# A change to a kernel

A Trainium2 kernel in Tile for eight cores. Each change is traced through the code before it is run; then its result is given, and at the end why.

## The reference

~~~python
import jax, jax.numpy as jnp
from jax import lax
import numpy as np
D_MODEL = 4096
BATCH = 1
SEQ = 256
DEPTH = 1
MEM_LEN = 256
HEAD_DIM = 128
DIL_GROUPS = ((128, 1), (512, 4), (2048, 16))
ATTN_WIDTH = 3 * D_MODEL // 8
CONV_WIDTH = 3 * D_MODEL // 8
XATTN_WIDTH = D_MODEL // 4
MIX_WIDTH = ATTN_WIDTH + CONV_WIDTH + XATTN_WIDTH
N_ATTN_HEADS = ATTN_WIDTH // HEAD_DIM
HEADS_PER_DIL = N_ATTN_HEADS // len(DIL_GROUPS)
N_XATTN_HEADS = 4
XATTN_HEAD_DIM = XATTN_WIDTH // N_XATTN_HEADS
CONV_K = 3
IN_COLS = 4 * ATTN_WIDTH + 4 * CONV_WIDTH + 2 * XATTN_WIDTH
BLOCK = 128
ROPE_THETA = 10000.0
EPS = 1e-6
NEG_INF = -1e30
kernel_name = "hybrid_dilated_conv_memory_layer"
def rms_norm(x, g):
    x32 = x.astype(jnp.float32)
    y = x32 * lax.rsqrt(jnp.mean(x32 * x32, axis=-1, keepdims=True) + EPS)
    return (y * g.astype(jnp.float32)).astype(x.dtype)
def rope(x, pos):
    half = x.shape[-1] // 2
    inv = 1.0 / (ROPE_THETA ** (jnp.arange(half, dtype=jnp.float32) / half))
    ang = pos.astype(jnp.float32)[:, None] * inv[None, :]
    cos = jnp.cos(ang)[:, None, :]
    sin = jnp.sin(ang)[:, None, :]
    x32 = x.astype(jnp.float32)
    x1, x2 = x32[..., :half], x32[..., half:]
    return jnp.concatenate([x1 * cos - x2 * sin, x2 * cos + x1 * sin], axis=-1).astype(x.dtype)
def dilated_window_attention(q, k, v, window, dilation):
    b, s, h, dh = q.shape
    steps = window // dilation
    L = s // dilation
    nb = -(-L // BLOCK)
    Lp = nb * BLOCK
    bd = b * dilation
    def to_sub(t):
        t = t.reshape(b, L, dilation, h, dh).transpose(0, 2, 1, 3, 4).reshape(bd, L, h, dh)
        return jnp.pad(t, ((0, 0), (0, Lp - L), (0, 0), (0, 0)))
    def band(t):
        tp = jnp.pad(t, ((0, 0), (BLOCK, 0), (0, 0), (0, 0))).reshape(bd, nb + 1, BLOCK, h, dh)
        return jnp.concatenate([tp[:, :-1], tp[:, 1:]], axis=2)
    qb = to_sub(q).reshape(bd, nb, BLOCK, h, dh)
    kb = band(to_sub(k))
    vb = band(to_sub(v))
    scores = jnp.einsum('znqhd,znkhd->znhqk', qb, kb,
                        preferred_element_type=jnp.float32) * (dh ** -0.5)
    qi = jnp.arange(BLOCK)[:, None]
    kk = jnp.arange(2 * BLOCK)[None, :]
    dist = qi + BLOCK - kk
    key_pos = (jnp.arange(nb)[:, None, None] - 1) * BLOCK + kk[None]
    valid = (dist >= 0) & (dist <= steps) & (key_pos >= 0)
    scores = jnp.where(valid[None, :, None], scores, NEG_INF)
    lse = jax.nn.logsumexp(scores, axis=-1)
    p = jnp.exp(scores - lse[..., None])
    out = jnp.einsum('znhqk,znkhd->znqhd', p.astype(v.dtype), vb)
    out = out.reshape(b, dilation, Lp, h, dh)[:, :, :L].transpose(0, 2, 1, 3, 4).reshape(b, s, h, dh)
    lse = lse.transpose(0, 1, 3, 2).reshape(b, dilation, Lp, h)[:, :, :L]
    lse = lse.transpose(0, 2, 1, 3).reshape(b, s, h)
    return out, lse
def short_conv(u, w):
    s = u.shape[1]
    up = jnp.pad(u, ((0, 0), (CONV_K - 1, 0), (0, 0)))
    y = up[:, 0:s] * w[0]
    for j in range(1, CONV_K):
        y = y + up[:, j:j + s] * w[j]
    return y
def memory_cross_attention(q, mk, mv):
    scores = jnp.einsum('bshd,bmhd->bhsm', q, mk,
                        preferred_element_type=jnp.float32) * (q.shape[-1] ** -0.5)
    p = jax.nn.softmax(scores, axis=-1)
    return jnp.einsum('bhsm,bmhd->bshd', p.astype(mv.dtype), mv)
def setup_float32(seed: int = 0) -> dict:
    key = jax.random.key(0)
    ks = jax.random.split(key, 10)
    f32 = jnp.float32
    x = jax.random.normal(ks[0], (BATCH, SEQ, D_MODEL), f32)
    mem = jax.random.normal(ks[1], (BATCH, MEM_LEN, D_MODEL), f32)
    pre_norm = 1.0 + 0.05 * jax.random.normal(ks[2], (DEPTH, D_MODEL), f32)
    w_in = jax.random.normal(ks[3], (DEPTH, D_MODEL, IN_COLS), f32) * D_MODEL ** -0.5
    conv_w = jax.random.normal(ks[4], (DEPTH, CONV_K, CONV_WIDTH), f32) * CONV_K ** -0.5
    mem_norm = 1.0 + 0.05 * jax.random.normal(ks[5], (DEPTH, D_MODEL), f32)
    w_mem_kv = jax.random.normal(ks[6], (DEPTH, D_MODEL, 2 * XATTN_WIDTH), f32) * D_MODEL ** -0.5
    w_out = jax.random.normal(ks[7], (DEPTH, MIX_WIDTH, D_MODEL), f32) * MIX_WIDTH ** -0.5
    post_norm = 1.0 + 0.05 * jax.random.normal(ks[8], (DEPTH, D_MODEL), f32)
    return {"x": x, "mem": mem, "pre_norm": pre_norm, "w_in": w_in, "conv_w": conv_w,
            "mem_norm": mem_norm, "w_mem_kv": w_mem_kv, "w_out": w_out,
            "post_norm": post_norm}
def reference_float32(x, mem, pre_norm, w_in, conv_w, mem_norm, w_mem_kv, w_out, post_norm):
    b, s, _ = x.shape
    m_len = mem.shape[1]
    pos = jnp.arange(s)
    mem_pos = jnp.arange(m_len)
    sizes = (ATTN_WIDTH,) * 4 + (CONV_WIDTH,) * 4 + (XATTN_WIDTH,) * 2
    split_pts = [int(c) for c in np.cumsum(sizes)[:-1]]
    for layer in range(DEPTH):
        h = rms_norm(x, pre_norm[layer])
        proj = h @ w_in[layer]
        q_a, k_a, v_a, z_a, u_c, b_c, c_c, z_c, q_x, z_x = jnp.split(proj, split_pts, axis=-1)
        q_a = rope(q_a.reshape(b, s, N_ATTN_HEADS, HEAD_DIM), pos)
        k_a = rope(k_a.reshape(b, s, N_ATTN_HEADS, HEAD_DIM), pos)
        v_a = v_a.reshape(b, s, N_ATTN_HEADS, HEAD_DIM)
        outs, lses = [], []
        for g, (window, dil) in enumerate(DIL_GROUPS):
            sl = slice(g * HEADS_PER_DIL, (g + 1) * HEADS_PER_DIL)
            o, l = dilated_window_attention(q_a[:, :, sl], k_a[:, :, sl], v_a[:, :, sl], window, dil)
            outs.append(o)
            lses.append(l)
        o = jnp.stack(outs, axis=2)
        alpha = jax.nn.softmax(jnp.stack(lses, axis=2), axis=2)
        y_attn = (o * alpha[..., None].astype(o.dtype)).reshape(b, s, ATTN_WIDTH)
        y_attn = y_attn * jax.nn.silu(z_a)
        y_conv = b_c * short_conv(c_c * u_c, conv_w[layer]) * jax.nn.silu(z_c)
        mkv = rms_norm(mem, mem_norm[layer]) @ w_mem_kv[layer]
        mk, mv = jnp.split(mkv, 2, axis=-1)
        mk = rope(mk.reshape(b, m_len, N_XATTN_HEADS, XATTN_HEAD_DIM), mem_pos)
        mv = mv.reshape(b, m_len, N_XATTN_HEADS, XATTN_HEAD_DIM)
        qx = rope(q_x.reshape(b, s, N_XATTN_HEADS, XATTN_HEAD_DIM), pos + m_len)
        y_x = memory_cross_attention(qx, mk, mv).reshape(b, s, XATTN_WIDTH) * jax.nn.silu(z_x)
        y = jnp.concatenate([y_attn, y_conv, y_x], axis=-1) @ w_out[layer]
        x = x + rms_norm(y, post_norm[layer])
    return x
_drawn_inputs = setup_float32
def setup_float32(seed=0):
    import zlib
    import numpy as np
    out = dict(_drawn_inputs(seed))
    spreads = {}
    factors = {'mem_norm': 8.0}
    for name, (base, spread) in spreads.items():
        noise = np.random.default_rng([zlib.crc32(name.encode()), seed]).standard_normal(out[name].shape)
        drawn = base * np.exp(spread * noise) if base else spread * noise
        out[name] = __import__('jax').numpy.asarray(drawn.astype(out[name].dtype))
    for name, factor in factors.items():
        out[name] = (out[name] * factor).astype(out[name].dtype)
    return out
def setup_inputs():
    return {k: jnp.asarray(v).astype(jnp.bfloat16) for k, v in setup_float32(0).items()}
def reference(**inputs):
    out = reference_float32(**{k: v.astype(jnp.float32) for k, v in inputs.items()})
    return jax.tree.map(lambda v: v.astype(jnp.bfloat16), out)
~~~

## The kernel

This version passes the check below. Parts that the changes do not touch are left out, as marked.

~~~python
from contextlib import ExitStack
import ml_dtypes
import numpy as np
import concourse.bass as bass
from concourse import mybir
from concourse.libnrt import (
    PhysicalAddress,
    get_dma_mask_from_physical,
    logical_to_physical_core_id,
)
BF = mybir.dt.bfloat16
F32 = mybir.dt.float32
F16 = mybir.dt.float16
ALU = mybir.AluOpType
ACTF = mybir.ActivationFunctionType
AX = mybir.AxisListType
POOL = mybir.EngineType.Pool
EPS = 1e-6
D = 4096
S = 256
DEPTH_A = 5
DEPTH_B = 4
DEPTH_C = 3
KT = 32
def input_shard_spec():
    chip = ("core_a", "core_b", "hbm")
    return {
        "w_out": (None, None, chip),
        "post_norm": (None, chip),
        "mem": (None, None, chip),
        "mem_norm": (None, chip),
    }
def _rope_tables():
    def cs(half, pos):
        inv = 1.0 / (10000.0 ** (np.arange(half, dtype=np.float64) / half))
        ang = inv[:, None] * np.asarray(pos, np.float64)[None, :]
        return np.cos(ang), np.sin(ang)
# ... lines 38 to 43 left out
    one, zero = np.ones((128, S)), np.zeros((128, S))
# ... lines 45 to 51 left out
def _masks():
    out = np.zeros((2, 128, 3, S), np.float32)
    j = np.arange(S)[None, :]
    for h in range(2):
        i = np.arange(128)[:, None] + 128 * h
        for g, dil in enumerate((1, 4, 16)):
            d = i - j
            ok = (d >= 0) & (d % dil == 0) & (d // dil <= 128)
            out[h, :, g, :] = np.where(ok, 0.0, -1e30)
    return out.reshape(2, 128, 3 * S)
# ... lines 62 to 73 left out
def _split_engines(masks, counts):
    taken, got = 0, []
    for mask, n in zip(masks, counts):
        free = [e for e in range(16) if mask >> e & 1 and not taken >> e & 1][:n]
        assert len(free) == n, (masks, counts)
        m = sum(1 << e for e in free)
        taken |= m
        got.append(m)
    return got
def kernel(tc, ins, outs):
# ... lines 84 to 89 left out
    conv_w = ins["conv_w"][0]
# ... lines 91 to 95 left out
    rope_d = nc.inline_tensor(_rope_tables(), name="rope_tabs")
# ... lines 97 to 105 left out
    def core_idx(eng):
        pid = eng.partition_id()
        return eng.snap(pid // 2), eng.snap(pid // 4), eng.snap(pid % 4), eng.snap(pid % 2)
    with ExitStack() as es:
        consts = es.enter_context(tc.sbuf_pool(name="consts", bufs=1))
        wpool = es.enter_context(tc.sbuf_pool(name="wts", bufs=10))
        big = es.enter_context(tc.sbuf_pool(name="big", bufs=1))
        work = es.enter_context(tc.sbuf_pool(name="work", bufs=2))
        one = es.enter_context(tc.sbuf_pool(name="one", bufs=1))
        psum = es.enter_context(tc.psum_pool(name="ps", bufs=6))
        psum_t = es.enter_context(tc.psum_pool(name="pst", bufs=2))
        can1 = one.tile([128, 2816], BF, name="can1")
        can2 = one.tile([128, 2, 2, 2, 128], BF, name="can2")
        ySall = one.tile([128, 8, 3, 128], BF, name="ySall")
        yXall = one.tile([128, 8, 2, 128], BF, name="yXall")
        can3 = one.tile([128, 2, 258], BF, name="can3")
        can4 = one.tile([128, 258], BF, name="can4")
        yTall = one.tile([128, 8, 2, 128], BF, name="yTall")
        yHall = one.tile([128, 8, 128], BF, name="yHall")
        mTall = big.tile([128, 8, 1028], BF, name="mTall", tag="mT")
        ces = ExitStack()
        cc = ces.enter_context(
            tc.collective(
                replica_groups=groups,
                shared_outs=[t[:] for t in (can1, can2, can3, can4, ySall, yXall, yTall, yHall, mTall)],
                sems=9,
            )
        )
        gam = consts.tile([64, 128], BF, name="gam")
        nc.vector.memset(gam[:], 0.0)
        ident = consts.tile([128, 128], BF, name="ident")
# ... lines 137 to 139 left out
        j_s, s_s, m_s, h_s = core_idx(nc.sync)
        j_a, s_a, m_a, h_a = core_idx(nc.scalar)
        gcv = consts.tile([16, 128], BF, name="gcv")
        nc.vector.memset(gcv[:], 0.0)
        xn = [big.tile([128, D], BF, name="xn%d" % t) for t in range(2)]
        mn = one.tile([128, 2, 512], BF, name="mn", tag="mn")
        loads = []
        def load(dst, src, depth):
            ins_ = nc.sync.dma_start(out=dst, in_=src)
            if len(loads) >= depth:
                tc.add_manual_dep(
                    ins_.ins, loads[-depth].ins.name,
                    mybir.DependencyInfo(mybir.DependencyClass.Sync, mybir.DependencyReason.DATA),
                    reason="bounded queue",
                )
            loads.append(ins_)
        m_v = mem.rearrange("(t p) d -> p t d", p=128)
        wa = w_in[:, 0:6144].rearrange("(kt p) (m g s c) -> p kt m g s c", p=128, m=4, g=3, s=2)
        wx = w_in[:, 12288:14336].rearrange("(kt p) (q s b c) -> p kt q s b c", p=128, q=2, s=2, b=2)
        wm = w_mkv.rearrange("(kt p) (q s b c) -> p kt q s b c", p=128, q=2, s=2, b=2)
        wc = w_in[:, 6144:12288].rearrange("(kt p) (s c) -> p kt s c", p=128, s=4)
        wo = w_out.rearrange("(kt p) c -> p kt c", p=128)
        mq_s = nc.sync.snap(m_s // 2)
        identf = consts.tile([128, 128], F32, name="identf")
        tab = consts.tile([128, 6, S], F32, name="rope")
        tab16 = consts.tile([128, 6, S], F16, name="rope16")
        mask = consts.tile([128, 3 * S], BF, name="mask")
        gpost = consts.tile([128, 512], BF, name="gpost")
        def load_x(c):
            for t in range(2):
                load(
                    xn[t][:, c * 512 : (c + 1) * 512],
                    x[t * 128 : (t + 1) * 128, c * 512 : (c + 1) * 512],
                    DEPTH_A,
                )
        w1 = []
        load_x(0)
        for c in range(8):
            w = wpool.tile([128, 4, 1024], BF, name="w")
            ks = slice(4 * c, 4 * c + 4)
            for g in range(3):
                load(
                    w[:, :, g * 256 : (g + 1) * 256],
                    wa[:, ks, bass.ds(m_s, 1), g, bass.ds(s_s, 1), :].rearrange(
                        "p k o i d -> p k (o i d)"
                    ), DEPTH_A)
                if g == (1 if c == 0 else 0) and c < 7:
                    load_x(c + 1)
            load(
                w[:, :, 768:1024],
                wx[
                    :, ks, bass.ds(mq_s, 1), bass.ds(s_s, 1), bass.ds(h_s, 1), :
                ].rearrange("p k o i b d -> p k (o i b d)"), DEPTH_A)
            w1.append(w)
            if c == 3:
                load(mn[:], m_v, DEPTH_A)
            if c == 5:
                load(identf[:], identf_d[:, :], DEPTH_A)
                load(
                    tab16[:], rope_d[bass.ds(m_s, 1)].rearrange("o t p s -> p (o t) s"), DEPTH_A)
                for t in range(3):
                    load(
                        gcv[5 * t : 5 * t + 3, :], conv_w[:, bass.ds(j_s * 384 + t * 128, 128)], DEPTH_A)
        load(
            mask[:], mask_d[bass.ds(h_s, 1)].rearrange("o p s -> p (o s)"), DEPTH_A)
        w2 = []
        for c in range(2):
            w = wpool.tile([128, 16, 256], BF, name="w")
            for e in range(4):
                ks = slice(16 * c + 4 * e, 16 * c + 4 * e + 4)
                load(
                    w[:, 4 * e : 4 * e + 4],
                    wm[
                        :, ks, bass.ds(1 - mq_s, 1), bass.ds(s_s, 1), bass.ds(h_s, 1), :
                    ].rearrange("p k o i b d -> p k (o i b d)"), DEPTH_B)
            w2.append(w)
        w3 = []
        k0 = 0
        while k0 < KT:
            n = min(5, KT - k0)
            w = wpool.tile([128, n, 2, 384], BF, name="w")
            for ka, kb in ((0, 3), (3, 5)) if n > 3 else ((0, n),):
                for q in range(2):
                    load(
                        w[:, ka:kb, q, :],
                        wc[
                            :, k0 + ka : k0 + kb, bass.ds(2 * q + h_s, 1),
                            bass.ds(j_s * 384, 384),
                        ].rearrange("p k o c -> p k (o c)"),
                        DEPTH_B,
                    )
            w3.append(w)
            k0 += n
        sel = consts.tile([128, 2], F32, name="sel")
        load(sel[:], sel_d[bass.ds(h_s, 1)].rearrange("o p s -> p (o s)"), DEPTH_B)
        load(gpost[:], post[0:1, :].partition_broadcast(128), DEPTH_B)
        w5 = []
        cv = w_out[1536:3072].rearrange("(j t p) c -> p j t c", t=3, p=128)
        rows = [
            (wo[:, 0:4, :], wo[:, 4:8, :]),
            (wo[:, 8:12, :], wo[:, 24:28, :]),
            (wo[:, 28:32, :], cv[:, :, 2, :]),
            (cv[:, :, 0, :], cv[:, :, 1, :]),
        ]
        for pair in rows:
            w = wpool.tile([128, 8, 512], BF, name="w")
            for e in range(4):
                load(
                    w[:, 2 * e : 2 * e + 2],
                    pair[e // 2][:, 2 * (e % 2) : 2 * (e % 2) + 2, :],
                    DEPTH_C,
                )
            w5.append(w)
        wz = consts.tile([128, 256], BF, name="wz")
        nc.vector.memset(wz[:], 0.0)
        wps = psum_t.tile([128, 256], F32, name="tp")
        for n in range(14):
            nc.tensor.matmul(wps[:], lhsT=wz[:, 0:128], rhs=wz[:], start=True, stop=True)
        gps = psum_t.tile([128, 64], BF, name="tp")
        nc.tensor.transpose(gps[:], gam[:], ident[0:64, 0:64])
        gT = consts.tile([128, 64], F32, name="gT")
        nc.vector.tensor_copy(gT[:], gps[:])
        xT = big.tile([128, KT, S], BF, name="xT")
        def transpose_in(src, c0, dst, g, split=False):
            tp = psum_t.tile([128, 4, S], BF, name="tp")
            for k in range(4):
                for t in range(2):
                    col = c0 + k * 128
                    nc.tensor.transpose(
                        tp[:, k, t * 128 : (t + 1) * 128], src(t)[:, col : col + 128], ident[:]
                    )
# ... lines 271 to 286 left out
        acc1 = [psum.tile([128, 2, S], F32, name="acc") for _ in range(4)]
        def x_in(c):
            transpose_in(lambda t: xn[t], c * 512, xT[:, 4 * c : 4 * c + 4, :], gT[:, 4 * c : 4 * c + 4], c == 0)
        def share_mem():
            mmsg = one.tile([128, 1028], BF, name="mmsg", tag="sc")
            transpose_in(lambda t: mn[:, t], 0, mmsg[:, 0:1024].rearrange("p (k s) -> p k s", k=4), gT[:, 32:36])
            ms = one.tile([128, 2], F32, name="ms")
            for t in range(2):
                junk = one.tile([128, 1024], BF, name="junk", tag="ctz")
                nc.scalar.activation(
                    junk[:, 0:512], mn[:, t, :], ACTF.Square, accum_out=ms[:, t : t + 1]
                )
            nc.vector.tensor_copy(mmsg[:, 1024:1026], ms[:])
            nc.vector.tensor_tensor(
                out=mmsg[:, 1026:1028], in0=ms[:], in1=mmsg[:, 1024:1026], op=ALU.subtract
            )
            inc = cc.remote_dma_broadcast_einops(
                mTall[:], mmsg[:], remote_sem=cc.sems[0], repeat="R p s -> S p R s"
            )
            cc.wait_inc(cc.sems[0], inc, acquire=[mTall[:]])
        def rstd_bcast(ss, nm):
            v = one.tile([128, 2], F32, name=nm + "v")
            nc.vector.tensor_scalar(v[:], ss[:], 1.0 / D, EPS, op0=ALU.mult, op1=ALU.add)
            nc.scalar.activation(v[:], v[:], ACTF.Sqrt)
            r = one.tile([128, 2], F32, name=nm + "r")
            nc.vector.reciprocal(r[:], v[:])
            bps = psum_t.tile([128, S], F32, name="tp")
            rb = one.tile([128, 2, 128], F32, name="rb")
            nc.vector.tensor_copy(rb[:], r[:].unsqueeze(2).to_broadcast([128, 2, 128]))
            for t in range(2):
                nc.tensor.matmul(
                    bps[:, t * 128 : (t + 1) * 128], lhsT=rb[:, t], rhs=identf[:],
                    start=True, stop=True,
                )
            rbc = one.tile([128, S], F32, name=nm + "rbc")
            nc.vector.tensor_copy(rbc[:], bps[:])
            return rbc
        xsp = one.tile([128, 2, 8], F32, name="xsp")
        def x_sq(c):
            for t in range(2):
                junk = one.tile([128, 1024], BF, name="junk", tag="ctz")
                nc.scalar.activation(
                    junk[:, 0:512], xn[t][:, c * 512 : (c + 1) * 512], ACTF.Square,
                    accum_out=xsp[:, t, c : c + 1],
                )
        x_in(0)
        for c in range(8):
# ... lines 334 to 336 left out
            if c == 7:
                xss = one.tile([128, 2], F32, name="xss")
                nc.vector.tensor_reduce(xss[:], xsp[:], axis=AX.X, op=ALU.add)
                rx = rstd_bcast(xss, "x")
                for q in range(4):
                    nc.gpsimd.tensor_tensor(
                        out=tab[:, q, :], in0=tab16[:, q, :], in1=rx[:], op=ALU.mult
                    )
            steps = [(k, u) for k in range(4) for u in range(8)]
            if c in (0, 7):
                steps = [(k, 2 * v + e) for v in range(4) for k in range(4) for e in range(2)]
            for n_, (k, u) in enumerate(steps):
                kk = 4 * c + k
                nc.tensor.matmul(
                    acc1[u // 2][:, u % 2, :],
                    lhsT=w1[c][:, k, u * 128 : (u + 1) * 128],
                    rhs=xT[:, kk, :],
                    start=(kk == 0 and u % 2 == 0),
                    stop=(kk == KT - 1),
                    skip_group_check=True,
                )
            if c == 4:
                share_mem()
        mss = one.tile([128, 2], F32, name="mss")
        nc.vector.tensor_reduce(
            mss[:],
            mTall[:, :, 1024:1028].rearrange("p r (a t) -> p t r a", t=2),
            axis=AX.XY,
            op=ALU.add,
        )
        rm = rstd_bcast(mss, "m")
        for q in range(4, 6):
            nc.gpsimd.tensor_tensor(out=tab[:, q, :], in0=tab16[:, q, :], in1=rm[:], op=ALU.mult)
        mR = one.tile([128, 2, 2, 3, 128], BF, name="mR")
        mX = one.tile([128, 2, 2, 128], BF, name="mX")
        def th(ap):
            return ap.rearrange("p (t s) -> p t s", t=2)
        def acc(u):
            return acc1[u // 2][:, u % 2, :]
        for g in range(3):
            t1 = work.tile([128, 2, S], F32, name="t1")
            t2 = work.tile([128, 2, S], F32, name="t2")
            def tb(q, lo, hi):
                return tab[lo:hi, q, :].unsqueeze(1).to_broadcast([hi - lo, 2, S])
            nc.vector.tensor_tensor(out=t1[:], in0=acc1[g][:], in1=tb(0, 0, 128), op=ALU.mult)
            nc.vector.tensor_tensor(
                out=t2[0:64], in0=acc1[g][64:128], in1=tb(1, 0, 64), op=ALU.mult
            )
            nc.vector.tensor_tensor(
                out=t2[64:128], in0=acc1[g][0:64], in1=tb(1, 64, 128), op=ALU.mult
            )
            for a in range(2):
                nc.gpsimd.tensor_tensor(
                    out=mR[:, a, :, g, :], in0=th(t1[:, a]), in1=th(t2[:, a]), op=ALU.add
                )
        def rope_pair(a0, a1, cos, sin, outs_):
            for o, (p, q, op) in enumerate(((a0, a1, ALU.subtract), (a1, a0, ALU.add))):
                t1 = work.tile([128, 2, S], F32, name="t1")
                t2 = work.tile([128, 2, S], F32, name="t2")
                nc.vector.tensor_tensor(out=t1[:, 0], in0=p, in1=cos, op=ALU.mult)
                nc.vector.tensor_tensor(out=t2[:, 0], in0=q, in1=sin, op=ALU.mult)
                nc.vector.tensor_tensor(out=outs_[o], in0=th(t1[:, 0]), in1=th(t2[:, 0]), op=op)
        rope_pair(
            acc(6), acc(7), tab[:, 2, :], tab[:, 3, :], [mX[:, :, 0, :], mX[:, :, 1, :]]
        )
        def group_exchange(dst_tile, moves, recv):
            for arm in tc.SwitchCoreId([POOL], n=256):
                r, tgt = _arm_targets(arm)
                lst = moves(r % 4)
                ms = _split_engines([tgt[q][1] for q, *_ in lst], [n for *_, n in lst])
                cc.remote_dma_fused(
                    [
                        bass.RemoteDMATransfer(
                            dma_engine_mask=m,
                            srcs=[s_],
                            dsts=[
                                bass.Dst(
                                    d_, rid=tgt[q][0].rid, pnc=tgt[q][0].pnc, write_sem=recv.sem
                                )
                            ],
                            alu_op=bass.HOSTGEN_ALU_COPY,
                        )
                        for (q, d_, s_, _), m in zip(lst, ms)
                    ]
                )
            cc.wait_inc(recv, 16, acquire=[dst_tile[:]])
        cQ, cK, cV = can1[:, 0:384], can1[:, 384:1152], can1[:, 1152:1920]
        cZ, cQX, cZX = can1[:, 1920:2304], can1[:, 2304:2560], can1[:, 2560:2816]
        def f2(ap):
            return ap.rearrange("p a b -> p (a b)")
        def f3(ap):
            return ap.rearrange("p a b c -> p (a b c)")
        def moves1(m):
            lst = []
            for q in range(4):
                a, h = divmod(q, 2)
                if m in (1, 2):
                    lst.append((q, cK if m == 1 else cV, f3(mR[:, a]), 3))
                else:
                    lst.append((q, cQ if m == 0 else cZ, f2(mR[:, a, h]), 3))
            for h in range(2):
                lst.append((2 * (m % 2) + h, cQX if m < 2 else cZX, f2(mX[:, h]), 2))
            return lst
        group_exchange(can1, moves1, cc.sems[1])
        acc2 = psum.tile([128, 2, S], F32, name="acc")
        for kk in range(KT):
            for u in range(2):
                nc.tensor.matmul(
                    acc2[:, u, :],
                    lhsT=w2[kk // 16][:, kk % 16, u * 128 : (u + 1) * 128],
                    rhs=mTall[:, kk // 4, (kk % 4) * S : (kk % 4 + 1) * S],
                    start=(kk == 0 and u == 0),
                    stop=(kk == KT - 1),
                    skip_group_check=True,
                )
        mM = one.tile([128, 2, 2, 128], BF, name="mM", tag="mn")
        rope_pair(
            acc2[:, 0, :], acc2[:, 1, :], tab[:, 4, :], tab[:, 5, :],
            [mM[:, :, 0, :], mM[:, :, 1, :]],
        )
        def moves2(m):
            d_ = f3(can2[:, 1 - m // 2])
            return [(2 * (m % 2) + h, d_, f3(mM[:]), 8) for h in range(2)]
        group_exchange(can2, moves2, cc.sems[2])
        yS = one.tile([128, 3, 128], BF, name="yS")
        yX = one.tile([128, 2, 128], BF, name="yX")
        def softmax(sc_ap, n, scale, nm):
            nmx = one.tile([128, 1], F32, name=nm + "nmx")
            nc.vector.tensor_reduce(nmx[:], sc_ap, axis=AX.X, op=ALU.max, negate=True)
            if scale != 1.0:
                nc.vector.tensor_scalar(nmx[:], nmx[:], scale, None, op0=ALU.mult)
            p = one.tile([128, n], BF, name=nm + "p")
            ssum = one.tile([128, 1], F32, name=nm + "sum")
            nc.scalar.activation(
                p[:], sc_ap, ACTF.Exp, bias=nmx[:], scale=scale, accum_out=ssum[:]
            )
            rs = one.tile([128, 1], F32, name=nm + "rs")
            nc.vector.reciprocal(rs[:], ssum[:])
            dg = one.tile([128, 128], BF, name=nm + "dg")
            nc.vector.tensor_scalar(dg[:], ident[:], rs[:], None, op0=ALU.mult)
            return p, dg
        att = {}
        def self_scores():
# ... lines 480 to 482 left out
            sc = one.tile([128, 3, S], F32, name="sc", tag="sc")
            sps0 = psum.tile([128, 2, S], F32, name="acc")
            sps1 = psum.tile([128, 2, S], F32, name="acc")
            sps = [sps0[:, 0, :], sps0[:, 1, :], sps1[:, 0, :]]
            for g in range(3):
                for t in range(2):
                    nc.tensor.matmul(
                        sps[g][:, t * 128 : (t + 1) * 128], lhsT=q3[:, g, :], rhs=k4[:, t, g, :],
                        start=True, stop=True, skip_group_check=True,
                    )
            mask3 = mask[:].rearrange("p (g s) -> p g s", g=3)
# ... lines 494 to 499 left out
            vps = psum_t.tile([128, 6, 128], BF, name="tp")
# ... lines 501 to 503 left out
            vt = one.tile([128, 6, 128], BF, name="vt")
            nc.vector.tensor_copy(vt[:], vps[:])
            att.update(p=p, dg=dg, vt=vt)
        def self_probs():
            p, dg = att["p"], att["dg"]
            pT = one.tile([128, 6, 128], BF, name="pT")
            for half in range(2):
                pps = psum.tile([128, 3, 128], F32, name="acc")
# ... lines 512 to 518 left out
            zz = one.tile([128, 5, 128], F32, name="zz")
# ... lines 520 to 530 left out
        def self_out():
            vt, pT, zz = att["vt"], att["pT"], att["zz"]
            ops = psum.tile([128, 3, 128], F32, name="acc")
# ... lines 534 to 545 left out
            )
            cc.wait_inc(cc.sems[3], inc, acquire=[ySall[:]])
        def mem_scores():
            mk = can2[:, 0]
            mv = can2[:, 1]
            qx = cQX.rearrange("p (u s) -> p u s", u=2)
            xps = psum.tile([128, S], F32, name="acc")
            for t in range(2):
                for u in range(2):
                    nc.tensor.matmul(
                        xps[:, t * 128 : (t + 1) * 128], lhsT=qx[:, u, :], rhs=mk[:, t, u, :],
                        start=(u == 0), stop=(u == 1), skip_group_check=True,
                    )
            px, dgx = softmax(xps[:], S, 256.0**-0.5, "x")
            mvps = psum_t.tile([128, 4, 128], BF, name="tp")
            for t in range(2):
                for u in range(2):
                    nc.tensor.transpose(mvps[:, t * 2 + u, :], mv[:, t, u, :], ident[:])
            mvt = one.tile([128, 4, 128], BF, name="mvt")
            nc.vector.tensor_copy(mvt[:], mvps[:])
            att.update(px=px, dgx=dgx, mvt=mvt)
        def mem_probs():
            px, dgx = att["px"], att["dgx"]
            pxps = psum.tile([128, 2, 128], F32, name="acc")
            for t in range(2):
                nc.tensor.matmul(
                    pxps[:, t, :], lhsT=px[:, t * 128 : (t + 1) * 128], rhs=dgx[:],
                    start=True, stop=True, skip_group_check=True,
                )
            pxT = one.tile([128, 2, 128], BF, name="pxT")
            nc.scalar.copy(pxT[:], pxps[:])
            att.update(pxT=pxT)
        def mem_out():
            mvt, pxT, zz = att["mvt"], att["pxT"], att["zz"]
            oxps = psum.tile([128, 2, 128], F32, name="acc")
            for u in range(2):
                for t in range(2):
                    nc.tensor.matmul(
                        oxps[:, u, :], lhsT=mvt[:, t * 2 + u, :], rhs=pxT[:, t, :],
                        start=(t == 0), stop=(t == 1), skip_group_check=True,
                    )
            nc.vector.scalar_tensor_tensor(
                out=yX[:], in0=oxps[:], scalar=0.5, in1=zz[:, 3:5, :],
                op0=ALU.mult, op1=ALU.mult,
            )
            inc = cc.remote_dma_broadcast_einops(
                yXall[:], yX[:], remote_sem=cc.sems[4], repeat="R p j s -> S p R j s"
            )
            cc.wait_inc(cc.sems[4], inc, acquire=[yXall[:]])
        def conv_half(a0, a1, n, nm):
            rb_ = rx[:].unsqueeze(1).to_broadcast([128, n, S])
            bz = one.tile([128, n, S], F32, name="cbz")
            nc.vector.tensor_tensor(out=bz[:], in0=a1, in1=rb_, op=ALU.mult)
            tz = one.tile([128, n, S], F32, name="ctz", tag="ctz")
            nc.scalar.activation(tz[:], bz[:], ACTF.Tanh, scale=0.5)
            nc.gpsimd.tensor_tensor(out=bz[:], in0=bz[:], in1=rb_, op=ALU.mult)
            nc.vector.tensor_scalar(
                tz[:], tz[:], sel[:, 1:2], sel[:, 0:1], op0=ALU.mult, op1=ALU.add
            )
            nc.vector.tensor_tensor(out=bz[:], in0=bz[:], in1=tz[:], op=ALU.mult)
            pr = one.tile([128, n, 2 + S], BF, name=nm + "pr")
            nc.vector.memset(pr[:, :, 0:2], 0.0)
            nc.vector.tensor_tensor(out=pr[:, :, 2 : 2 + S], in0=a0, in1=bz[:], op=ALU.mult)
            return pr
        def conv_moves(pr, dst, n):
            def moves(m):
                h = m % 2
                lst = []
                for q in range(2):
                    for t in range(n):
                        lst.append(
                            (m - h + q, dst[t][:, 0:130], pr[:, t, 128 * q : 128 * q + 130], 8 // n)
                            if h == 0
                            else (
                                m - h + q, dst[t][:, 130:258],
                                pr[:, t, 2 + 128 * q : 130 + 128 * q], 8 // n,
                            )
                        )
                return lst
            return moves
        def conv_y(src, ts, y):
            for src_, t, y_ in zip(src, ts, y):
                cwt = gcT[:, 5 * t : 5 * t + 3]
                tmp = work.tile([128, 128], F32, name="ccv")
                nc.vector.tensor_scalar(tmp[:], src_[:, 0:128], cwt[:, 0:1], None, op0=ALU.mult)
                for j in (1, 2):
                    nc.vector.scalar_tensor_tensor(
                        out=tmp[:], in0=src_[:, j : j + 128], scalar=cwt[:, j : j + 1], in1=tmp[:],
                        op0=ALU.mult, op1=ALU.add,
                    )
                nc.vector.tensor_tensor(out=y_, in0=tmp[:], in1=src_[:, 130:258], op=ALU.mult)
        gps = psum_t.tile([128, 16], BF, name="tp")
        nc.tensor.transpose(gps[:], gcv[:], ident[0:16, 0:16])
        gcT = consts.tile([128, 16], F32, name="gcT")
        nc.vector.tensor_copy(gcT[:], gps[:])
        acc3 = [psum.tile([128, 2, S], F32, name="acc") for _ in range(2)]
        hooks = {14: self_scores, 22: mem_scores, 26: self_probs, 29: self_out}
        for kk in range(KT):
            if kk in hooks:
                hooks[kk]()
            for q in range(2):
                for t in range(2):
                    nc.tensor.matmul(
                        acc3[q][:, t, :],
                        lhsT=w3[kk // 5][:, kk % 5, q, t * 128 : (t + 1) * 128],
                        rhs=xT[:, kk, :],
                        start=(kk == 0 and t == 0),
                        stop=(kk == KT - 1),
                        skip_group_check=True,
                    )
        prT = conv_half(acc3[0][:], acc3[1][:], 2, "T")
        dT = [can3[:, t] for t in range(2)]
        group_exchange(can3, conv_moves(prT, dT, 2), cc.sems[7])
        yT = one.tile([128, 2, 128], BF, name="yT")
        conv_y(dT, (0, 1), [yT[:, t] for t in range(2)])
        inc = cc.remote_dma_broadcast_einops(
            yTall[:], yT[:], remote_sem=cc.sems[5], repeat="R p t s -> S p R t s"
        )
        cc.wait_inc(cc.sems[5], inc, acquire=[yTall[:]])
        acc4 = psum.tile([128, 2, S], F32, name="acc")
        hooks = {2: mem_probs, 8: mem_out}
        for kk in range(KT):
            if kk in hooks:
                hooks[kk]()
            for q in range(2):
                nc.tensor.matmul(
                    acc4[:, q, :],
                    lhsT=w3[kk // 5][:, kk % 5, q, 256:384],
                    rhs=xT[:, kk, :],
                    start=(kk == 0 and q == 0),
                    stop=(kk == KT - 1),
                    skip_group_check=True,
                )
        prH = conv_half(acc4[:, 0:1, :], acc4[:, 1:2, :], 1, "H")
        group_exchange(can4, conv_moves(prH, [can4[:]], 1), cc.sems[8])
        yH = one.tile([128, 128], BF, name="yH")
        conv_y([can4[:]], (2,), [yH[:]])
        inc = cc.remote_dma_broadcast_einops(
            yHall[:], yH[:], remote_sem=cc.sems[6], repeat="R p s -> S p R s"
        )
        cc.wait_inc(cc.sems[6], inc, acquire=[yHall[:]])
        ces.close()
        finall = big.tile([128, 2, 8, 514], BF, name="finall", tag="mT")
        ces = ExitStack()
        cc = ces.enter_context(
            tc.collective(replica_groups=groups, shared_outs=[finall[:]], sems=2)
        )
        po = [psum.tile([128, 512], F32, name="acc") for _ in range(2)]
        def project(t, lo_, hi_):
            order = []
            for kt in range(12):
                order.append((kt // 8, kt % 8, ySall[:, 2 * (kt % 4) + t, kt // 4, :]))
            for kt in range(8):
                order.append((1 + kt // 4, (4 + kt) % 8, yXall[:, 2 * (kt // 2) + t, kt % 2, :]))
            for u in range(2):
                for j in range(4):
                    order.append((3, 4 * u + j, yTall[:, 2 * j + t, u, :]))
            for j in range(4):
                order.append((2, 4 + j, yHall[:, 2 * j + t, :]))
            for n in range(lo_, hi_):
                c, k, lhsT = order[n]
                nc.tensor.matmul(
                    po[t][:], lhsT=lhsT, rhs=w5[c][:, k, :], start=(n == 0), stop=(n == 31)
                )
        def gather(t):
            msg = work.tile([128, 514], BF, name="msg")
            sqj = one.tile([128, 1024], BF, name="junk", tag="ctz")
            pss = work.tile([128, 1], F32, name="pss")
            nc.scalar.activation(sqj[:, 0:512], po[t][:], ACTF.Square, accum_out=pss[:])
            nc.vector.tensor_tensor(out=msg[:, 0:512], in0=po[t][:], in1=gpost[:], op=ALU.mult)
            nc.vector.tensor_copy(msg[:, 512:513], pss[:])
            nc.vector.tensor_tensor(
                out=msg[:, 513:514], in0=pss[:], in1=msg[:, 512:513], op=ALU.subtract
            )
            recv = cc.sems[t]
            for arm in tc.SwitchCoreId([POOL], n=256):
                r, tgt = _arm_targets(arm, 8)
                def send(q, slots, n):
                    pa, mask = tgt[q]
                    ms = _split_engines([mask] * len(slots), [n] * len(slots))
                    cc.remote_dma_fused(
                        [
                            bass.RemoteDMATransfer(
                                dma_engine_mask=m,
                                srcs=[msg[:]],
                                dsts=[
                                    bass.Dst(
                                        finall[:, t, slot], rid=pa.rid, pnc=pa.pnc,
                                        write_sem=recv.sem,
                                    )
                                ],
                                alu_op=bass.HOSTGEN_ALU_COPY,
                            )
                            for slot, m in zip(slots, ms)
                        ]
                    )
                send(0, [r], 8)
                if r:
                    for e in range(4):
                        send(r, [2 * e, 2 * e + 1], 8)
            cc.wait_inc(recv, 64, acquire=[finall[:, t]])
        def scale_of(t):
            parts = finall[:, t, :, 512:514]
            v = work.tile([128, 1], F32, name="fv")
            nc.vector.tensor_reduce(v[:], parts, axis=AX.XY, op=ALU.add)
            nc.vector.tensor_scalar(v[:], v[:], 1.0 / D, EPS, op0=ALU.mult, op1=ALU.add)
            nc.scalar.activation(v[:], v[:], ACTF.Sqrt)
            nc.vector.reciprocal(v[:], v[:])
            return v
        def store(t, r0, n, ot):
            nc.sync.dma_start(
                out=out[t * 128 : (t + 1) * 128, r0 * 512 : (r0 + n) * 512],
                in_=ot[:, 0:n].rearrange("p r c -> p (r c)"),
            )
        def finish(t, v, r0, n):
            ot = wpool.tile([128, 4, 512], BF, name="w")
            nc.vector.scalar_tensor_tensor(
                out=ot[:, 0:n],
                in0=finall[:, t, r0 : r0 + n, 0:512],
                scalar=v[:],
                in1=xn[t][:, r0 * 512 : (r0 + n) * 512].rearrange("p (r c) -> p r c", r=n),
                op0=ALU.mult,
                op1=ALU.add,
            )
            store(t, r0, n, ot)
        def finish_pe(t, v, r0, n):
            dv = one.tile([128, 128], BF, name="dv")
            nc.vector.tensor_scalar(dv[:], ident[:], v[:], None, op0=ALU.mult)
            ot = wpool.tile([128, 4, 512], BF, name="w")
            for r in range(r0, r0 + n):
                ps = psum.tile([128, 512], F32, name="acc")
                nc.tensor.matmul(
                    ps[:], lhsT=ident[:], rhs=xn[t][:, r * 512 : (r + 1) * 512],
                    start=True, stop=False,
                )
                nc.tensor.matmul(
                    ps[:], lhsT=dv[:], rhs=finall[:, t, r, 0:512], start=False, stop=True
                )
                nc.scalar.copy(ot[:, r - r0], ps[:])
                if (r - r0) % 2:
                    nc.sync.dma_start(
                        out=out[t * 128 : (t + 1) * 128, (r - 1) * 512 : (r + 1) * 512],
                        in_=ot[:, r - r0 - 1 : r - r0 + 1].rearrange("p r c -> p (r c)"),
                    )
        project(0, 0, 28)
        project(1, 0, 6)
        project(0, 28, 32)
        gather(0)
        project(1, 6, 32)
        v0 = scale_of(0)
        finish(0, v0, 0, 2)
        gather(1)
        finish(0, v0, 2, 4)
        finish(0, v0, 6, 2)
        v1 = scale_of(1)
        finish_pe(1, v1, 4, 4)
        finish(1, v1, 0, 2)
        finish(1, v1, 2, 2)
        ces.close()
        pe_order.close()
~~~

## The check

Each version is built for the chip and then run in the instruction-level simulator with its race detector on. The run must end, and the outputs must be finite and agree with the reference within bounds. A version can fail by a data race, a semaphore race, a deadlock, NaN or inf, wrong values, a read of memory that it has not written, or a refusal by the build. The simulator fills memory that was never written with NaN and refuses most reads of bytes that still belong to an earlier tile. Tile gives a tile its slot at its first write; tiles of one tag take their slots in the order in which the code first writes them, while other ready work may be reordered; a deadlock over slots is found when the kernel is built.

## Change 1, to the kernel above

~~~diff
--- before.py
+++ after.py
@@ -191,28 +191,15 @@
                     :, ks, bass.ds(mq_s, 1), bass.ds(s_s, 1), bass.ds(h_s, 1), :
                 ].rearrange("p k o i b d -> p k (o i b d)"), DEPTH_A)
             w1.append(w)
-            if c == 3:
-                load(mn[:], m_v, DEPTH_A)
             if c == 5:
                 load(identf[:], identf_d[:, :], DEPTH_A)
                 load(
-                    tab16[:], rope_d[bass.ds(m_s, 1)].rearrange("o t p s -> p (o t) s"), DEPTH_A)
-                for t in range(3):
-                    load(
-                        gcv[5 * t : 5 * t + 3, :], conv_w[:, bass.ds(j_s * 384 + t * 128, 128)], DEPTH_A)
+                    tab16[:, 0:4],
+                    rope_d[bass.ds(m_s, 1), 0:4].rearrange("o t p s -> p (o t) s"),
+                    DEPTH_A,
+                )
         load(
             mask[:], mask_d[bass.ds(h_s, 1)].rearrange("o p s -> p (o s)"), DEPTH_A)
-        w2 = []
-        for c in range(2):
-            w = wpool.tile([128, 16, 256], BF, name="w")
-            for e in range(4):
-                ks = slice(16 * c + 4 * e, 16 * c + 4 * e + 4)
-                load(
-                    w[:, 4 * e : 4 * e + 4],
-                    wm[
-                        :, ks, bass.ds(1 - mq_s, 1), bass.ds(s_s, 1), bass.ds(h_s, 1), :
-                    ].rearrange("p k o i b d -> p k (o i b d)"), DEPTH_B)
-            w2.append(w)
         w3 = []
         k0 = 0
         while k0 < KT:
@@ -229,17 +216,35 @@
                         DEPTH_B,
                     )
             w3.append(w)
+            if k0 == 5:
+                load(mn[:], m_v, DEPTH_B)
             k0 += n
+        load(
+            tab16[:, 4:6],
+            rope_d[bass.ds(m_s, 1), 4:6].rearrange("o t p s -> p (o t) s"),
+            DEPTH_B,
+        )
         sel = consts.tile([128, 2], F32, name="sel")
         load(sel[:], sel_d[bass.ds(h_s, 1)].rearrange("o p s -> p (o s)"), DEPTH_B)
+        w2 = []
+        for c in range(2):
+            w = wpool.tile([128, 16, 256], BF, name="w")
+            for e in range(4):
+                ks = slice(16 * c + 4 * e, 16 * c + 4 * e + 4)
+                load(
+                    w[:, 4 * e : 4 * e + 4],
+                    wm[
+                        :, ks, bass.ds(1 - mq_s, 1), bass.ds(s_s, 1), bass.ds(h_s, 1), :
+                    ].rearrange("p k o i b d -> p k (o i b d)"), DEPTH_B)
+            w2.append(w)
         load(gpost[:], post[0:1, :].partition_broadcast(128), DEPTH_B)
         w5 = []
         cv = w_out[1536:3072].rearrange("(j t p) c -> p j t c", t=3, p=128)
         rows = [
             (wo[:, 0:4, :], wo[:, 4:8, :]),
-            (wo[:, 8:12, :], wo[:, 24:28, :]),
-            (wo[:, 28:32, :], cv[:, :, 2, :]),
-            (cv[:, :, 0, :], cv[:, :, 1, :]),
+            (wo[:, 8:12, :], cv[:, :, 0, :]),
+            (cv[:, :, 1, :], cv[:, :, 2, :]),
+            (wo[:, 24:28, :], wo[:, 28:32, :]),
         ]
         for pair in rows:
             w = wpool.tile([128, 8, 512], BF, name="w")
@@ -355,18 +360,6 @@
                     stop=(kk == KT - 1),
                     skip_group_check=True,
                 )
-            if c == 4:
-                share_mem()
-        mss = one.tile([128, 2], F32, name="mss")
-        nc.vector.tensor_reduce(
-            mss[:],
-            mTall[:, :, 1024:1028].rearrange("p r (a t) -> p t r a", t=2),
-            axis=AX.XY,
-            op=ALU.add,
-        )
-        rm = rstd_bcast(mss, "m")
-        for q in range(4, 6):
-            nc.gpsimd.tensor_tensor(out=tab[:, q, :], in0=tab16[:, q, :], in1=rm[:], op=ALU.mult)
         mR = one.tile([128, 2, 2, 3, 128], BF, name="mR")
         mX = one.tile([128, 2, 2, 128], BF, name="mX")
         def th(ap):
@@ -438,26 +431,6 @@
                 lst.append((2 * (m % 2) + h, cQX if m < 2 else cZX, f2(mX[:, h]), 2))
             return lst
         group_exchange(can1, moves1, cc.sems[1])
-        acc2 = psum.tile([128, 2, S], F32, name="acc")
-        for kk in range(KT):
-            for u in range(2):
-                nc.tensor.matmul(
-                    acc2[:, u, :],
-                    lhsT=w2[kk // 16][:, kk % 16, u * 128 : (u + 1) * 128],
-                    rhs=mTall[:, kk // 4, (kk % 4) * S : (kk % 4 + 1) * S],
-                    start=(kk == 0 and u == 0),
-                    stop=(kk == KT - 1),
-                    skip_group_check=True,
-                )
-        mM = one.tile([128, 2, 2, 128], BF, name="mM", tag="mn")
-        rope_pair(
-            acc2[:, 0, :], acc2[:, 1, :], tab[:, 4, :], tab[:, 5, :],
-            [mM[:, :, 0, :], mM[:, :, 1, :]],
-        )
-        def moves2(m):
-            d_ = f3(can2[:, 1 - m // 2])
-            return [(2 * (m % 2) + h, d_, f3(mM[:]), 8) for h in range(2)]
-        group_exchange(can2, moves2, cc.sems[2])
         yS = one.tile([128, 3, 128], BF, name="yS")
         yX = one.tile([128, 2, 128], BF, name="yX")
         def softmax(sc_ap, n, scale, nm):
@@ -639,7 +612,7 @@
         gcT = consts.tile([128, 16], F32, name="gcT")
         nc.vector.tensor_copy(gcT[:], gps[:])
         acc3 = [psum.tile([128, 2, S], F32, name="acc") for _ in range(2)]
-        hooks = {14: self_scores, 22: mem_scores, 26: self_probs, 29: self_out}
+        hooks = {20: share_mem, 27: self_scores}
         for kk in range(KT):
             if kk in hooks:
                 hooks[kk]()
@@ -656,14 +629,15 @@
         prT = conv_half(acc3[0][:], acc3[1][:], 2, "T")
         dT = [can3[:, t] for t in range(2)]
         group_exchange(can3, conv_moves(prT, dT, 2), cc.sems[7])
-        yT = one.tile([128, 2, 128], BF, name="yT")
-        conv_y(dT, (0, 1), [yT[:, t] for t in range(2)])
-        inc = cc.remote_dma_broadcast_einops(
-            yTall[:], yT[:], remote_sem=cc.sems[5], repeat="R p t s -> S p R t s"
-        )
-        cc.wait_inc(cc.sems[5], inc, acquire=[yTall[:]])
+        def conv_T_out():
+            yT = one.tile([128, 2, 128], BF, name="yT")
+            conv_y(dT, (0, 1), [yT[:, t] for t in range(2)])
+            inc = cc.remote_dma_broadcast_einops(
+                yTall[:], yT[:], remote_sem=cc.sems[5], repeat="R p t s -> S p R t s"
+            )
+            cc.wait_inc(cc.sems[5], inc, acquire=[yTall[:]])
         acc4 = psum.tile([128, 2, S], F32, name="acc")
-        hooks = {2: mem_probs, 8: mem_out}
+        hooks = {2: self_probs, 5: self_out, 16: conv_T_out}
         for kk in range(KT):
             if kk in hooks:
                 hooks[kk]()
@@ -678,35 +652,76 @@
                 )
         prH = conv_half(acc4[:, 0:1, :], acc4[:, 1:2, :], 1, "H")
         group_exchange(can4, conv_moves(prH, [can4[:]], 1), cc.sems[8])
-        yH = one.tile([128, 128], BF, name="yH")
-        conv_y([can4[:]], (2,), [yH[:]])
-        inc = cc.remote_dma_broadcast_einops(
-            yHall[:], yH[:], remote_sem=cc.sems[6], repeat="R p s -> S p R s"
+        def conv_H_out():
+            yH = one.tile([128, 128], BF, name="yH")
+            conv_y([can4[:]], (2,), [yH[:]])
+            inc = cc.remote_dma_broadcast_einops(
+                yHall[:], yH[:], remote_sem=cc.sems[6], repeat="R p s -> S p R s"
+            )
+            cc.wait_inc(cc.sems[6], inc, acquire=[yHall[:]])
+        mss = one.tile([128, 2], F32, name="mss")
+        nc.vector.tensor_reduce(
+            mss[:],
+            mTall[:, :, 1024:1028].rearrange("p r (a t) -> p t r a", t=2),
+            axis=AX.XY,
+            op=ALU.add,
         )
-        cc.wait_inc(cc.sems[6], inc, acquire=[yHall[:]])
+        rm = rstd_bcast(mss, "m")
+        for q in range(4, 6):
+            nc.gpsimd.tensor_tensor(out=tab[:, q, :], in0=tab16[:, q, :], in1=rm[:], op=ALU.mult)
+        acc2 = psum.tile([128, 2, S], F32, name="acc")
+        for kk in range(KT):
+            if kk == 16:
+                conv_H_out()
+            for u in range(2):
+                nc.tensor.matmul(
+                    acc2[:, u, :],
+                    lhsT=w2[kk // 16][:, kk % 16, u * 128 : (u + 1) * 128],
+                    rhs=mTall[:, kk // 4, (kk % 4) * S : (kk % 4 + 1) * S],
+                    start=(kk == 0 and u == 0),
+                    stop=(kk == KT - 1),
+                    skip_group_check=True,
+                )
+        mM = one.tile([128, 2, 2, 128], BF, name="mM", tag="mn")
+        rope_pair(
+            acc2[:, 0, :], acc2[:, 1, :], tab[:, 4, :], tab[:, 5, :],
+            [mM[:, :, 0, :], mM[:, :, 1, :]],
+        )
+        def moves2(m):
+            d_ = f3(can2[:, 1 - m // 2])
+            return [(2 * (m % 2) + h, d_, f3(mM[:]), 8) for h in range(2)]
+        group_exchange(can2, moves2, cc.sems[2])
+        po = [psum.tile([128, 512], F32, name="acc") for _ in range(2)]
+        def project(t, lo_, hi_):
+            order = []
+            for kt in range(12):
+                order.append((kt // 8, kt % 8, ySall[:, 2 * (kt % 4) + t, kt // 4, :]))
+            for u in range(2):
+                for j in range(4):
+                    order.append((1 + u, 4 * (1 - u) + j, yTall[:, 2 * j + t, u, :]))
+            for j in range(4):
+                order.append((2, 4 + j, yHall[:, 2 * j + t, :]))
+            for kt in range(8):
+                order.append((3, kt, yXall[:, 2 * (kt // 2) + t, kt % 2, :]))
+            for n in range(lo_, hi_):
+                c, k, lhsT = order[n]
+                nc.tensor.matmul(
+                    po[t][:], lhsT=lhsT, rhs=w5[c][:, k, :], start=(n == 0), stop=(n == 31)
+                )
+        project(0, 0, 24)
+        project(1, 0, 2)
+        mem_scores()
+        project(1, 2, 10)
+        mem_probs()
+        project(1, 10, 13)
+        mem_out()
+        project(1, 13, 24)
         ces.close()
         finall = big.tile([128, 2, 8, 514], BF, name="finall", tag="mT")
         ces = ExitStack()
         cc = ces.enter_context(
             tc.collective(replica_groups=groups, shared_outs=[finall[:]], sems=2)
         )
-        po = [psum.tile([128, 512], F32, name="acc") for _ in range(2)]
-        def project(t, lo_, hi_):
-            order = []
-            for kt in range(12):
-                order.append((kt // 8, kt % 8, ySall[:, 2 * (kt % 4) + t, kt // 4, :]))
-            for kt in range(8):
-                order.append((1 + kt // 4, (4 + kt) % 8, yXall[:, 2 * (kt // 2) + t, kt % 2, :]))
-            for u in range(2):
-                for j in range(4):
-                    order.append((3, 4 * u + j, yTall[:, 2 * j + t, u, :]))
-            for j in range(4):
-                order.append((2, 4 + j, yHall[:, 2 * j + t, :]))
-            for n in range(lo_, hi_):
-                c, k, lhsT = order[n]
-                nc.tensor.matmul(
-                    po[t][:], lhsT=lhsT, rhs=w5[c][:, k, :], start=(n == 0), stop=(n == 31)
-                )
         def gather(t):
             msg = work.tile([128, 514], BF, name="msg")
             sqj = one.tile([128, 1024], BF, name="junk", tag="ctz")
@@ -787,19 +802,14 @@
                         out=out[t * 128 : (t + 1) * 128, (r - 1) * 512 : (r + 1) * 512],
                         in_=ot[:, r - r0 - 1 : r - r0 + 1].rearrange("p r c -> p (r c)"),
                     )
-        project(0, 0, 28)
-        project(1, 0, 6)
-        project(0, 28, 32)
+        project(0, 24, 32)
         gather(0)
-        project(1, 6, 32)
-        v0 = scale_of(0)
-        finish(0, v0, 0, 2)
+        project(1, 24, 32)
         gather(1)
-        finish(0, v0, 2, 4)
-        finish(0, v0, 6, 2)
-        v1 = scale_of(1)
-        finish_pe(1, v1, 4, 4)
-        finish(1, v1, 0, 2)
-        finish(1, v1, 2, 2)
+        for t in range(2):
+            v = scale_of(t)
+            finish_pe(t, v, 4, 4)
+            finish(t, v, 0, 2)
+            finish(t, v, 2, 2)
         ces.close()
         pe_order.close()
~~~

### Trace

1. The hunks, in diff order.
- Load hunk: removes the early `load(mn[:], m_v, ...)`, splits `tab16` into `0:4` and (later) `4:6`, removes three `load(gcv[5 * t : 5 * t + 3, :], ...)`, and removes `w2` from before `w3` (pool tag `w`, 10 slots).
- Second load hunk: `mn` is loaded at `k0 == 5`, then `tab16[:, 4:6]`, `sel`, the two `w2` tiles; `rows` of `w5` are reordered.
- `share_mem` leaves the `c == 4` trip; `mss`, `rm` and `tab[:, 4:6]` leave their place, as do `acc2`, `mM` and `moves2` (PSUM tag `acc`, 6 slots; `sems[0]`, `sems[2]`).
- Hooks of the `acc3` loop become `{20: share_mem, 27: self_scores}`; those of `acc4` become `{2: self_probs, 5: self_out, 16: conv_T_out}`.
- `conv_H_out` runs at `kk == 16` of `acc2`; `po` and `project` move before `ces.close()` with a new `order`.
- Tail: `project(0, 24, 32)`, two gathers, then a loop over `t` with `finish_pe` and `finish`.

2. Slots of tag `w`. First-write order is `w1` (0 to 7), `w3` (8 to 14, sizes 5x6 and 2), `w2` (15, 16), `w5` (17 to 20), then the `ot` tiles. Tiles 8 and 9 take the two free slots; 10 to 17 reuse `w1[0]` to `w1[7]`; 18 to 20 reuse `w3[0]` to `w3[2]`. Can a load wait for something that waits for that load? `w3[6]` needs `w1[4]`, freed by the first matmul loop. `w5[3]` needs `w3[2]`, last read at `kk = 14` of the `acc4` loop. Nothing before that trip reads `w5`, whose first reader is `project(0, 0, 24)`. `w2` needs `w1[5]` and `w1[6]`, also freed by the first loop. No cycle.

3. `mn` and `tab16`. `mn` is written after `w3[1]` and read in `share_mem` at `kk = 20`, so the write comes first in code and the read depends on it. `mM` with tag `mn` follows all of `share_mem`. `tab16[:, 0:4]` feeds the `q in range(4)` loop at `c == 7`; `tab16[:, 4:6]` feeds `for q in range(4, 6)`, now after the `acc4` loop. Every plane is written before its reader. The sliced source `rope_d[..., 0:4]` with `o = 1` gives 4 planes, matching `tab16[:, 0:4]`.

4. Tags `sc` and `ctz`. `mmsg` is first written at hook 20, `sc` at hook 27, so `sc` waits for the broadcast's read of `mmsg`, which needs nothing from `self_scores`. `junk` in `share_mem` comes before `tz` of `conv_half`. Both orders agree with code order.

5. PSUM tag `acc`, 6 banks. `acc1` takes 4 and `acc3` 2. `sps0` and `sps1` need banks of `acc1`, which the rope reads free before the conv loop. Then come `acc4`, two `pps`, `ops`, `acc2`, `po[0]`, `po[1]`, `xps`, `pxps`, `oxps`. While `po` is open, at most `po[0]`, `po[1]` and two or three short tiles are live. Does `po[1]` get written before `xps`? Yes: `project(1, 0, 2)` precedes `mem_scores()`. The long groups in `po` sit in their own banks; the Trainium skill's PSUM page says a `first_mm` clears bits only in the bank that it writes, so the interleaved groups do not disturb them.

6. Data order of the exchanges. `conv_T_out` at `kk = 16` of `acc4` reads `can3` after its `wait_inc(recv, 16, ...)`; `conv_H_out` reads `can4` after its exchange. `yTall` and `yHall` are acquired before `project(0, 0, 24)`. `mem_scores` reads `can2` after the `sems[2]` exchange, and `mem_out` finishes `yXall` before `ces.close()`. `zz` comes from `self_probs`, which is partly left out, but still runs before `mem_out`. Semaphores 0 to 8 each keep a single use.

7. Weight indices in `project`. `w5[1]` is (`wo` 8:12, `cv` t=0), `w5[2]` is (`cv` t=1, `cv` t=2), `w5[3]` is (`wo` 24:28, 28:32). For `kt = 8` to 11: `(1, 0..3)`, rows 8 to 11. `u = 0`: `(1, 4 + j)`, t=0. `u = 1`: `(2, j)`, t=1. `yHall`: `(2, 4 + j)`, t=2. `yXall`: `(3, kt)`, rows 24 to 31. The count is 12 + 8 + 4 + 8 = 32, so `stop` at `n == 31` holds. `n < 24` never touches `yXall`; that is also right, as its first use is at 24.

8. Tail. Every column block of both halves is stored: `finish_pe(t, v, 4, 4)`, then 0:2 and 2:4. `dv` is one slot reused, which only serialises. `finall` takes `mTall`'s slot; its last read is in the `acc2` matmuls and the collective is closed first.

9. The removed `gcv` loads. Which lines write `gcv` now? `gcv = consts.tile([16, 128], BF, name="gcv")` and `nc.vector.memset(gcv[:], 0.0)` are kept. The old writer was `load(gcv[5 * t : 5 * t + 3, :], conv_w[:, bass.ds(j_s * 384 + t * 128, 128)], DEPTH_A)`, for t = 0, 1, 2, rows 0:3, 5:8, 10:13. The added lines of the first hunk load only `tab16[:, 0:4]`. The second load hunk adds `mn`, `tab16[:, 4:6]` and `w2`. No later hunk names `gcv` or `conv_w`. The omitted lines 137 to 139 stand before `gcv` is created, so they cannot hold a load into it. The other omitted lines are unchanged and the base kernel's loads of these rows are the printed ones.

10. What follows from zeros. `nc.tensor.transpose(gps[:], gcv[:], ident[0:16, 0:16])` gives zeros, and `gcT` is all 0. In `conv_y`, `tmp = src * cwt[:, 0:1]` is 0, and for j = 1 and 2 `src * 0 + tmp` is 0. Then `y_ = tmp * src_[:, 130:258]` is 0. So `yT` and `yH` are zero on all eight cores, and `yTall` and `yHall` carry zeros into 12 of the 32 contraction tiles. The memset keeps this from being an unwritten read, so no NaN arises.

11. Size of the error. The reference has `y_conv = b_c * short_conv(c_c * u_c, conv_w[layer]) * silu(z_c)` with `conv_w` of spread about 3^-0.5, so the missing part is 1536 of 4096 mixed columns with no small factor. `rms_norm(y, post_norm)` rescales the rest to unit size, so the term added to `x` is of order one and changes direction. This is far beyond bf16 rounding.

12. Weighing. Slots, banks, semaphores, indices and exchange order close in steps 2 to 8. The dropped `conv_w` loads are certain on every schedule and give finite, wrong outputs. The forecast is a run that ends and then fails the comparison.

Verdict before the run: it gives wrong values (chance of passing: 3 in 100).

### Result

The version gave wrong values.

~~~text
AssertionError: relative error 1.337171e-01 > 2e-2
assert 0.133717099484708 < 0.02
~~~

## Trying a fix

Step 9 found this fault. The relative error 1.337171e-01 against 2e-2 is finite and wrong, as a zero `gcv` gives. A repair must load the three `conv_w` row groups before the `gcT` transpose; beside `tab16[:, 0:4]` they keep their old queue place.

~~~diff
--- before.py
+++ after.py
@@ -199,4 +199,7 @@
                     DEPTH_A,
                 )
+                for t in range(3):
+                    load(
+                        gcv[5 * t : 5 * t + 3, :], conv_w[:, bass.ds(j_s * 384 + t * 128, 128)], DEPTH_A)
         load(
             mask[:], mask_d[bass.ds(h_s, 1)].rearrange("o p s -> p (o s)"), DEPTH_A)
~~~

The loads follow the memset and precede the transpose, so `gcT` holds the taps at columns `5 * t` to `5 * t + 2`, which `conv_y` reads. No tile or slot is added, and the bounded queue only gains three entries that wait for nothing later. The main risk is a second value fault that the zero convolution hid, in the reordered `w5` rows; the indices of step 7 agree with `rows`, so a pass is likely. Chance of passing: 92 in 100.

The patched version passed the check.

The pass confirms that the three restored loads were what the outputs lacked, and that no second fault above the bound sat behind the zero convolution; the patched version was not run on a chip. The patch cures the fault. It gives up only the removal of the `gcv` loads, while the other moves of the change stay. A place after the `c` loop, just before the `mask` load, also precedes the transpose.

## Why change 1 failed

The rule comes from the code: where a tile is cleared and then partly loaded, the loads bring the values, while the memset alone already makes every later read legal. Where the zeros are only multiplied and added, as here, a dropped load then shows only when the values are compared. Before the change, the loop `for t in range(3):` under `if c == 5:` wrote the taps over the zeros ahead of the transpose into `gps`. A chip would multiply by the same zeros and return the same kind of wrong output (not run).

The trace in hindsight. Step 9 decided the case: it listed the surviving writers of `gcv` and found only the memset. Step 10 followed the zeros to "12 of the 32 contraction tiles", which recounts as 8 + 4. Step 7's sum 12 + 8 + 4 + 8 = 32 and step 2's slot map (`w1` 8, `w3` 7, `w2` 2, `w5` 4 over 10 slots) also hold.

Step 11 rightly expected an error beyond bf16 rounding. It did not weigh the conv part against the memory branch: the run gives 0.134, and the factor 8.0 on `mem_norm` enlarges that branch, which likely makes the conv share of `y` small.

Step 6 leaned on `self_probs`, partly left out. The patched version differs only in the restored loads, so the reordered slots, banks and exchanges of steps 2 to 8 pass in the simulator.

To carry over. When a change moves a group of loads, match every removed `load` with an added one that fills the same part of the same tile, unless nothing reads that part any more; where the zeros are only multiplied and added, a tile that keeps its zero memset turns a dropped load that is still needed into finite wrong values and not into NaN.
